# A change to a kernel

A Trainium2 kernel in raw Bass. Each change is traced through the code before it is run; then its result is given, and at the end why.

## The inputs

From the reference program:

~~~python
D_MODEL = 2048
BATCH = 1
SEQ = 512
DEPTH = 1
D_MIX = D_MODEL
SSM_WIDTH = D_MIX // 2
SSM_GROUP = 16
SSM_GROUPS = SSM_WIDTH // SSM_GROUP
SSM_STATE = 64
SSM_CHUNK = 128
DIFF_WIDTH = D_MIX // 4
DIFF_HEADS = 4
DIFF_HEAD_DIM = DIFF_WIDTH // (2 * DIFF_HEADS)
DIFF_V_DIM = 2 * DIFF_HEAD_DIM
XATTN_WIDTH = D_MIX - SSM_WIDTH - DIFF_WIDTH
XATTN_HEADS = 4
XATTN_HEAD_DIM = XATTN_WIDTH // XATTN_HEADS
MEM_TOKENS = 256
ROPE_THETA = 10000.0
Q_BLOCK = 128
NORM_EPS = 1e-6
MASK_VALUE = -1e30
_first_inputs = first_inputs
_narrow_inputs = first_inputs
CHUNK = 64
MIX_WIDTH = D_MODEL
CONV_WIDTH = MIX_WIDTH // 2
CONV_GROUPS = 16
CONV_K = 3
GLA_WIDTH = MIX_WIDTH - CONV_WIDTH
GLA_HEADS = 4
GLA_DK = GLA_WIDTH // 2
GLA_HEAD_K = GLA_DK // GLA_HEADS
GLA_HEAD_V = GLA_WIDTH // GLA_HEADS
GLA_RANK = 16
GLA_TAU = 16.0
EPS = 1e-6
SPLIT_SIZES = (CONV_WIDTH, CONV_WIDTH, CONV_WIDTH, CONV_WIDTH,
               GLA_DK, GLA_DK, GLA_WIDTH, GLA_WIDTH, GLA_RANK)
N_KV = 4
def setup_inputs(seed=0):
    out = dict(first_inputs(seed))
    for name, value in second_inputs(seed + 1).items():
        if name != "x":
            out[name + "_2"] = value
    for name, value in third_inputs(seed + 2).items():
        if name != "x":
            out[name + "_3"] = value
    return out
def setup_inputs(seed=0):
    import zlib
    import numpy as np
    out = dict(_drawn_inputs(seed))
    spreads = {}
    factors = {'norm_g_2': 8.0,
     'conv_b_2': 8.0,
     'gla_w_up_2': 8.0,
     'gla_b_gate_2': 64.0,
     'gla_norm_g_2': 49.886}
    for name, (base, spread) in spreads.items():
        noise = np.random.default_rng([zlib.crc32(name.encode()), seed]).standard_normal(out[name].shape)
        drawn = base * np.exp(spread * noise) if base else spread * noise
        out[name] = __import__('jax').numpy.asarray(drawn.astype(out[name].dtype))
    for name, factor in factors.items():
        out[name] = (out[name] * factor).astype(out[name].dtype)
    return out
~~~

## The kernel

This version passes the check below. Parts that the changes do not touch are left out, as marked.

~~~python
import concourse.bass as bass
from concourse import mybir
from contextlib import ExitStack
import math
F32 = mybir.dt.float32
F32R = mybir.dt.float32r
I32 = mybir.dt.int32
ALU = mybir.AluOpType
ACT = mybir.ActivationFunctionType
AX = mybir.AxisListType
P = 128
SEQ = 512
D = 2048
KT = D // P
TT = SEQ // P
NC = 512
EPS = 1e-6
NEG = -1e30
RING = 4
SLOT = 1024
# ... lines 21 to 32 stand in the diff
SIDE_BANKS = (3, 4, 5, 6, 7)
class Lane:
    def __init__(self, eng, sem):
        self.eng, self.sem, self.n = eng, sem, 0
# ... lines 37 to 41 left out
def wo_columns(st):
    if st[0] == "wor":
        return slice(D - 256, D)
    return slice(st[2] * NC, min((st[2] + 1) * NC, D - 256))
class Banks:
# ... lines 47 to 49 left out
        self.at, self.turn = {}, {"P": 0, "S": 0, "N": 0}
# ... lines 51 to 58 left out
        before = self.freed[b]
        self.freed[b] += releases
        self.at[stage, key] = (b, self.uses[b], before, self.freed[b])
    def bank(self, stage, key=0):
        return self.at[stage, key][0]
    def take(self, pe, stage, key=0):
        b, _, before, _ = self.at[stage, key]
        if before:
            pe.wait_ge(self.free[b], before)
    def filled(self, stage, key=0):
        b, use, _, _ = self.at[stage, key]
        return self.full[b], use
    def full_sem(self, stage, key=0):
        return self.full[self.at[stage, key][0]]
    def free_sem(self, stage, key=0):
        return self.free[self.at[stage, key][0]]
    def released(self, stage, key=0):
        b, _, _, after = self.at[stage, key]
        return self.free[b], after
    def half_released(self, stage, key=0):
        b, _, _, after = self.at[stage, key]
        return self.free[b], after - 1
# ... lines 81 to 89 left out
    for st in script:
# ... lines 91 to 100 left out
S_G, S_H, S_N = 64, 16, 64
S_W = S_G * S_H
S_L = P // S_H
S_B = SEQ // S_L
S_CG = P // S_H
S_C = S_G // S_CG
DF_H, DF_D, DF_V = 4, 64, 128
XA_H, XA_D, MEM = 4, 128, 256
# ... lines 109 to 112 left out
def block1(K):
    nc, T, ps, bk = K.nc, K.T, K.ps, K.bk
    hT, yT, X = K.A_kt, K.B_kt, K.X
    Bf, Xf = K.B, X.rearrange("p t d -> p (t d)")
    h_hi, h_lo = K.A_parts.rearrange("p (k t) -> p k t", t=SEQ), K.X_parts.rearrange("p t (k c) -> p t k c", c=P)
# ... lines 118 to 179 left out
    half = K.arena(u2_at + 3 * SEQ)("half", SEQ)
# ... lines 181 to 204 left out
        st = ("tile", 1, name, i)
# ... lines 206 to 215 left out
    K.paired_tiles[1] = ut[0:2]
# ... lines 217 to 222 left out
    K.tiles[mt[0]]["after"] += [(("m_turn", tt), k4) for tt in range(2) for k4 in range(KT // 4)]
# ... lines 224 to 244 left out
    K.mids[qt[0][1]], K.mids[qt[0][2]] = [("rope_swap", 0, 0)], [("rope_swap", 0, 1)]
# ... lines 246 to 253 left out
    at = {u: n for n, u in enumerate(units)}
# ... lines 255 to 273 left out
        K.mids[tq] = [("vturn", h)] + attention_steps(n)
        script += [tq] + attention_steps(n + 1)
        K.mids[tk] = [("rope_swap", h + 1, 0)] + p2.pop(0)
        script += [tk, ("rope", h + 1, 0)] + attention_steps(n + 2)
        K.mids[tv] = [("rope_swap", h + 1, 1)] + p2.pop(0)
        script += [tv, ("rope", h + 1, 1)] + attention_steps(n + 3)
        n += 4
    K.mids[xt[0]] = [("vturn", DF_H - 1)] + attention_steps(n)
    script += [xt[0]] + p2.pop(0) + attention_steps(n + 1)
    K.mids[xt[1]] = attention_steps(n + 2)
# ... lines 284 to 288 left out
        K.mids[t_] = attention_steps(n) if n < len(units) + 3 else []
# ... lines 290 to 296 left out
    K.mids[gs[7]] = K.mids[gs[7]] + [("ych_parts", 0)]
    K.wo_order[1] = [4, 5, 6, 7, 0, 1, 2, 3]
# ... lines 299 to 304 left out
    for st in script + [m for ms in K.mids.values() for m in ms]:
# ... lines 306 to 328 left out
    s_pre, s_par, s_tab = K.sem("norm_pre_loaded"), K.sem("b1_params"), K.sem("b1_tables")
    s_mem, s_mem_scaled = K.sem("mem_loaded"), K.sem("mem_rows_scaled")
    K.s_mem = s_mem
# ... lines 332 to 354 left out
        for tt in range(MEM // P):
# ... lines 356 to 359 left out
    K.sp_first = sp_first
    def pool_params(pool):
        n = 0
        vec_of = lambda ap: ap.rearrange("o (k p) -> p (o k)", p=P)
        with nc.allow_non_contiguous_dma(reason="small per-channel parameters"):
# ... lines 365 to 370 left out
            for dst, src in ((norm_mem, vec_of(T["norm_mem"])), (b_glu, vec_of(T["b_glu"])),
# ... lines 372 to 374 left out
                pool.dma_start(dst, src).then_inc(s_par, 16)
                n += 16
        K.par_count[1] = n
# ... lines 378 to 383 left out
        for dst, src in ((b3[0][0:64], re), (b3[0][64:128], im), (b3[1][0:64], im), (b3[1][64:128], re)):
            pool.dma_start(dst, src).then_inc(s_bc[i], 16)
        cre, cim = (T[n][0, g].rearrange("g h p -> (g h) p") for n in ("ssm_c_re", "ssm_c_im"))
        for j, src in enumerate((cre, cim, cre)):
# ... lines 388 to 398 left out
    def pool_tile(pool, st):
        _, _, name, i = st
# ... lines 401 to 406 left out
    def pool_rope_swap(pool, st):
        _, h, j = st
# ... lines 409 to 493 left out
    def pe_x_turn(pe, st):
        tt = st[1]
        for k4 in range(KT // 4):
            pe.wait_ge(s_scaled, tt * (KT // 4) + k4 + 1)
            bk.take(pe, st, k4)
            for j in range(4):
                kk = 4 * k4 + j
                mm = nc.tensor.transpose(ps(st, k4)[:, j * P:(j + 1) * P], X[:, tt, kk * P:(kk + 1) * P], K.ident[:, :])
            mm.then_inc(bk.full_sem(st, k4), 1)
    def pe_m_turn(pe, st):
        tt = st[1]
        for k4 in range(KT // 4):
            pe.wait_ge(s_mem_scaled, tt * (KT // 4) + k4 + 1)
            bk.take(pe, st, k4)
            for j in range(4):
                kk = 4 * k4 + j
# ... lines 510 to 587 left out
        for tt in range(TT):
# ... lines 589 to 639 left out
        for tt in range(TT):
# ... lines 641 to 643 left out
        _, _, name, i = st
# ... lines 645 to 695 left out
        st = ("gain_rows", 0)
# ... lines 697 to 699 left out
        tt = st[1]
        cols = slice(0, D // 2 if tt == 0 else D)
# ... lines 702 to 704 left out
        tt = st[1]
# ... lines 706 to 715 left out
        tt = st[1]
# ... lines 717 to 723 left out
        tt = st[1]
        src = ("x_turn", tt)
        for k4 in range(KT // 4):
# ... lines 727 to 746 left out
        L(nc.scalar.activation(pc_re, pc_re, ACT.Copy, scale=sgn[:, 1:2]))
        L(nc.scalar.activation(pc_im, pc_im, ACT.Copy, scale=-1.0))
# ... lines 749 to 758 left out
        nc.scalar.activation(ropeS, ang, ACT.Sin, scale=sgn[:, 2:3]).then_inc(s_sa, 1)
        nc.scalar.activation(half, ang, ACT.Sin, scale=0.5).then_inc(s_sa, 1)
# ... lines 761 to 803 left out
    def act_at_s(act, L, st):
# ... lines 805 to 812 left out
        else:
            act.wait_ge(s_score, u - 15)
            act.wait_ge(*bk.filled(("at_t", u - 2)))
            nc.scalar.activation(e4[u % 2][0][:, 0:MEM], ps(st)[:, 0:MEM], ACT.Exp, bias=mx[:, u % 2, 0:1],
                                 scale=XA_D ** -0.5, accum_out=sums[:, u % 4, 0:1]).then_inc(s_exp, 1)
# ... lines 818 to 838 left out
    K.act_wo_row[1] = K.act_row_square[1] = act_wo_row
# ... lines 840 to 854 left out
    def vec_x_rstd(vec, L, st):
        tt = st[1]
        r1 = K.rstd[:, tt:tt + 1]
        if tt == 0:
            rows = X[:, 0, D // 2:D]
# ... lines 860 to 867 left out
    def vec_x_scale(vec, L, st):
        tt = st[1]
        for c in range(D // NC):
            cols = slice(c * NC, (c + 1) * NC)
# ... lines 872 to 874 left out
    def vec_m_rstd(vec, L, st):
        tt = st[1]
# ... lines 877 to 879 left out
        for c in range(D // NC):
            cols = slice(c * NC, (c + 1) * NC)
            nc.vector.tensor_scalar(mem_rows[:, tt, cols], mem_rows[:, tt, cols], r1, None, ALU.mult).then_inc(s_mem_scaled, 1)
    def vec_x_parts(vec, L, st):
        tt = st[1]
        src = ("x_turn", tt)
        for k4 in range(KT // 4):
            vec.wait_ge(*bk.half_released(src, k4))
            nc.vector.tensor_tensor(h_lo[:, tt, 4 * k4:4 * k4 + 4, :], ps(src, k4).rearrange("p (k t) -> p k t", t=P),
                                    h_hi[:, 4 * k4:4 * k4 + 4, tt * P:(tt + 1) * P], ALU.subtract).then_inc(bk.free_sem(src, k4), 1)
    def vec_m_turn(vec, L, st):
        tt = st[1]
        if tt == 0:
            vec.wait_ge(s_par, K.par_count[1])
        for k4 in range(KT // 4):
# ... lines 895 to 919 left out
    def vec_ss_3(vec, L, st):
# ... lines 921 to 925 left out
        vec.wait_ge(s_par, K.par_count[1])
# ... lines 927 to 966 left out
    def vec_powers(vec, L, st):
# ... lines 968 to 973 left out
        for j, src in ((0, pc_re), (2, pc_im)):
            for r in range(2):
                rows = slice(64 * r, 64 * r + 64)
# ... lines 977 to 988 left out
    def vec_rope_tab(vec, L, st):
        vec.wait_ge(s_tab, 32)
        vec.wait_ge(s_par, K.par_count[1])
# ... lines 992 to 1003 left out
    def vec_sp_a(vec, L, st):
# ... lines 1005 to 1028 left out
        four = [P, S_CG, S_L, S_H]
# ... lines 1030 to 1038 left out
        four = [P, S_CG, S_L + 1, S_H]
# ... lines 1040 to 1101 left out
    def vec_rope(vec, L, st):
        _, h, j = st
# ... lines 1104 to 1114 left out
    def vec_ych_parts(vec, L, st):
        for c in range(S_C):
            vec.wait_ge(s_chi, c + 1)
            nc.vector.tensor_tensor(ych_lo[:, c, :], ych[:, c, :], ych_hi[:, c, :], ALU.subtract).then_inc(s_clo, 1)
    def vec_tile(vec, L, st):
        _, _, name, i = st
# ... lines 1121 to 1127 left out
    def vec_at_s(vec, L, st):
# ... lines 1129 to 1141 left out
        else:
# ... lines 1143 to 1145 left out
            nc.vector.tensor_reduce(m, ps(st)[:, 0:MEM], AX.X, ALU.max).then_inc(bk.free_sem(st), 1)
            vec.wait_ge(*bk.half_released(st))
# ... lines 1148 to 1204 left out
    def vec_wo_row(vec, L, st, tt):
        if st[0:3] == ("wo", 1, 0) and tt == 0:
            vec.wait_ge(s_fg, 16)
        vec.wait_ge(*bk.half_released(st, tt))
        cols = wo_columns(st)
        nc.vector.tensor_tensor(mix[:, tt, cols], ps(st, tt)[:, 0:cols.stop - cols.start], gain_post[:, cols],
                                ALU.mult).then_inc(bk.free_sem(st, tt), 1)
    K.vec_wo_row[1] = vec_wo_row
    def vec_final(vec, L, st):
        tt = st[2]
# ... lines 1215 to 1220 left out
    K.y_base[1] = K.y_count
    K.y_count += KT
    K.mix_parts[1] = (K.A_parts.rearrange("p (k t) -> p k t", t=SEQ), K.B_parts.rearrange("p (k t) -> p k t", t=SEQ))
    K.sq_junk[1], K.wo_releases[1] = junk, 2
    K.wo_src[1] = (T["w_out"][0], yT)
    K.params[1] = pool_params
# ... lines 1227 to 1230 left out
    K.mix_wait[1] = mix_wait
    def glu_waits(pe, kk):
        pe.wait_ge(s_clo, kk + 1)
# ... lines 1234 to 1241 left out
    K.stage("vec", tile1=vec_tile, x_rstd=vec_x_rstd, x_scale=vec_x_scale, x_parts=vec_x_parts, m_rstd=vec_m_rstd, m_turn=vec_m_turn, ss_1=vec_ss_1,
            ss_3=vec_ss_3, powers=vec_powers, lam=vec_lam, rope_tab=vec_rope_tab, sp_a=vec_sp_a, sp_k=vec_sp_k,
            scan=vec_scan, rope=vec_rope, ych_parts=vec_ych_parts, at_s=vec_at_s, at_w=vec_at_w, at_v=vec_at_v, at_n=vec_at_n,
            at_o=vec_at_o, final1=vec_final)
# ... lines 1246 to 1252 left out
GLA_CH = 64
GLA_NC = SEQ // GLA_CH
GLA_TAU = 16.0
def block2(K):
    nc, T, ps, bk = K.nc, K.T, K.ps, K.bk
    yT, X = K.A_kt, K.X
    h_hi = K.B_parts.rearrange("p (k t) -> p k t", t=SEQ)
    h_lo = K.X_parts.rearrange("p t (k c) -> p t k c", c=P)
# ... lines 1261 to 1274 stand in the diff
    ab = a("b2_ab", NC)
    gd = a("b2_gd", NC)
    q = a("b2_q", 2, NC)
# ... lines 1278 to 1286 left out
    a.at[0] = 6 * D + TT * P
# ... lines 1288 to 1294 left out
    fg = K.work[:, 2 * D:3 * D]
    prm = K.keep(16 + 24 + 8 + 4 + 8)
    norm_g, conv_w, conv_b = prm[:, 0:16], prm[:, 16:40], prm[:, 40:48]
    b_gate, gla_g = prm[:, 48:52], prm[:, 52:60]
    K.norm_gain[2] = (norm_g, None)
# ... lines 1300 to 1305 left out
        st = ("tile", 2, name, i)
# ... lines 1307 to 1312 left out
    K.paired_tiles[2] = [script[-1], ("tile", 2, "gk", 0)]
# ... lines 1314 to 1321 left out
        K.mids[t[3]], K.mids[t[4]] = [("gla_u", h)], [("gla_o", h)]
# ... lines 1323 to 1328 left out
    K.wo_order[2] = [4, 5, 6, 7, 0, 1, 2, 3]
    mix_at = 4 * D + P
    K.mix_early[2] = (8, K.work_parts[:, mix_at:mix_at + 8 * NC].rearrange("p (k t) -> p k t", t=SEQ))
    script += [("wo", 2, n) for n in range(4)]
    script += [("final", 2, tt) for tt in range(TT)]
    for st in script + [(n, h) for n in ("gla_u", "gla_o", "gla_t") for h in range(GLA_H)]:
# ... lines 1335 to 1344 left out
    s_par = K.sem("b2_params")
# ... lines 1346 to 1353 left out
    def pool_params(pool):
        n = 0
        with nc.allow_non_contiguous_dma(reason="small per-channel parameters"):
            for dst, src in ((norm_g, T["norm_g_2"].rearrange("o (k p) -> p (o k)", p=P)),
# ... lines 1358 to 1363 left out
                pool.dma_start(dst, src).then_inc(s_par, 16)
                n += 16
        K.par_count[2] = n
    def pool_norm(pool, st):
        _, _, tt = st
# ... lines 1369 to 1379 left out
        pool.dma_start(x_keep[tt * P:(tt + 1) * P, :], X[:, tt, :]).then_inc(s_keep[tt], 16)
    def pool_wo(pool, st):
        if st[2] == 0:
            pool.wait_ge(K.y_done, K.y_base[2] + KT)
            for tt in range(TT):
                pool.dma_start(X[:, tt, :], x_keep[tt * P:(tt + 1) * P, :]).then_inc(s_back, 16)
# ... lines 1386 to 1398 left out
        for tt in range(TT):
            mm = nc.tensor.transpose(ps(st, "t")[:, tt * P:(tt + 1) * P], kd[:, tt * P:(tt + 1) * P], K.ident[:, :])
        mm.then_inc(bk.full_sem(st, "t"), 1)
    def pe_u(pe, st):
        h = st[1]
        pe.wait_ge(*bk.released(("gla_kt", h), "t"))
        for half in range(2):
            pe.wait_ge(*bk.released(("tile", 2, "gv", h), half))
        for half in range(2):
            for par in range(2):
                bk.take(pe, st, (half, par))
                for j in range(2):
                    tt = 2 * half + j
                    rows = slice(par * GLA_CH, (par + 1) * GLA_CH)
# ... lines 1413 to 1419 left out
        for half in range(2):
# ... lines 1421 to 1429 left out
        for half in range(2):
# ... lines 1431 to 1436 left out
    def act_tile(act, L, st):
        _, _, name, i = st
# ... lines 1439 to 1477 left out
    def act_gate(act, L, st):
        h = st[1]
        if h == 0:
            act.wait_ge(s_par, K.par_count[2])
        act.wait_ge(*bk.filled(st, "x"))
        nc.scalar.activation(ab[:, :], ps(st, "x"), ACT.Abs, bias=b_gate[:, h:h + 1]).then_inc(bk.free_sem(st, "x"), 1)
        act.wait_ge(*bk.half_released(st, "x"))
# ... lines 1485 to 1488 left out
        nc.scalar.activation(mn[:, :], mn[:, :], ACT.Exp, scale=1.0 / GLA_TAU).then_inc(s_act, 1)
        nc.scalar.activation(dec[:, :], bcum[:, GLA_CH - 1::GLA_CH], ACT.Exp, scale=1.0 / GLA_TAU).then_inc(s_act, 1)
# ... lines 1491 to 1496 left out
    def act_o(act, L, st):
# ... lines 1498 to 1500 left out
        for half in range(2):
# ... lines 1502 to 1510 left out
        nc.scalar.activation(o_root[:, :], o_ss[:, :], ACT.Sqrt, scale=1.0 / GLA_VD, bias=K.eps[:, 0:1]).then_inc(s_act, 1)
    def vec_tile(vec, L, st):
        _, _, name, i = st
        b = ps(st)
        if name == "cc":
            vec.wait_ge(*bk.filled(st))
            vec.wait_ge(*bk.released(("tile", 2, "ch", i)))
            if i == 0:
                L(nc.vector.memset(tmp_u[:, :, 0:2], 0.0))
                vec.wait_ge(s_par, K.par_count[2])
# ... lines 1521 to 1540 left out
    def vec_gate(vec, L, st):
        h = st[1]
        if h == 0:
            vec.wait_ge(s_par, K.par_count[2])
        vec.wait_ge(*bk.half_released(st, "x"))
# ... lines 1546 to 1554 left out
        nc.vector.tensor_tensor(mn.rearrange("p (c l) -> p c l", l=GLA_CH),
                                b3[:, :, GLA_CH - 1:GLA_CH].to_broadcast([P, GLA_NC, GLA_CH]), b3,
                                ALU.subtract).then_inc(s_vec, 1)
# ... lines 1558 to 1587 left out
        for half in range(2):
# ... lines 1589 to 1603 left out
    def vec_wo_row(vec, L, st, tt):
# ... lines 1605 to 1608 left out
        whole = K.work[:, tt * NC:tt * NC + c.stop - c.start]
# ... lines 1610 to 1612 left out
        nc.vector.tensor_tensor(whole, ps(st, tt)[:, 0:c.stop - c.start], X[:, tt, c], ALU.add).then_inc(bk.free_sem(st, tt), 1)
        vec.wait_ge(*bk.released(st, tt))
        nc.vector.tensor_tensor(X[:, tt, c], whole, fg[:, c], ALU.mult).then_inc(s_scaled, 1)
    K.vec_wo_row[2] = vec_wo_row
    def act_square_whole(act, st, tt):
        act.wait_ge(*bk.released(st, tt))
        c = wo_columns(st)
        K.act_square(act, st, tt, K.work[:, tt * NC:tt * NC + c.stop - c.start])
    def act_square_scaled(act, st, tt):
        act.wait_ge(s_scaled, TT * (st[2] if st[0] == "wo" else 4) + tt + 1)
        K.act_square(act, st, tt, X[:, tt, wo_columns(st)], second=True)
    def act_wo_row(act, st, tt):
        act_square_whole(act, st, tt)
        act_square_scaled(act, st, tt)
# ... lines 1627 to 1633 stand in the diff
    K.y_base[2] = K.y_count
    K.mix_wait[2] = lambda act, g: act.wait_ge(K.y_done, K.y_base[2] + (8 if g >= 4 else KT))
    K.y_count += 16
    K.params[2] = pool_params
    K.stage("pool", norm2=pool_norm, wo2=pool_wo)
    K.wait_gain[2] = lambda vec: vec.wait_ge(s_par, K.par_count[2])
    K.stage("pe", gla_gate=pe_gate, gla_kt=pe_kt, gla_u=pe_u, gla_o=pe_o, gla_t=pe_ot)
    K.stage("act", tile2=act_tile, gla_gate=act_gate, gla_kt=act_kt, gla_o=act_o)
    K.stage("vec", tile2=vec_tile, gla_gate=vec_gate, gla_u=vec_u, gla_n=vec_n, gla_t=vec_t, final2=vec_final)
    K.wo_src[2] = (T["w_out_2"][0], yT)
# ... lines 1644 to 1650 left out
N_CMP = (SEQ - C_LEN) // C_STEP + 1
# ... lines 1652 to 1660 left out
def modulation(K):
    nc, T, ps, bk = K.nc, K.T, K.ps, K.bk
    cT, sc = K.keep(KT), K.keep(KT)
    b_ada, mod = K.keep(3 * KT), K.keep(3 * KT)
    K.mod = mod
# ... lines 1666 to 1670 left out
    K.s_mod = s_mod = K.sem("modulation_ready")
# ... lines 1672 to 1675 left out
    def pool_ada(pool, st):
        _, part, kp = st
# ... lines 1678 to 1688 left out
    def vec_ada(vec, L, st):
        _, part, kp = st
# ... lines 1691 to 1719 left out
    for st in ada_stages():
        if st[0] == "ada_sum":
            K.uses[st] = [(0, "S", 1)]
    K.c_params = pool_params
# ... lines 1724 to 1727 left out
def block3(K):
    nc, T, ps, bk = K.nc, K.T, K.ps, K.bk
    yT, X = K.B_kt, K.X
    h_hi = K.A_parts.rearrange("p (k t) -> p k t", t=SEQ)
    lo_at = (WORK - D * 2) // 32 * 32
    h_lo = tuple(r.rearrange("p (k t) -> p k t", t=SEQ) for r in (K.B_parts[:, 0:2 * D], K.work_parts[:, lo_at:lo_at + 2 * D]))
    h_lo_f32 = tuple(r.rearrange("p (k t) -> p k t", t=SEQ) for r in (K.B[:, 0:2 * D], K.work[:, lo_at:lo_at + 2 * D]))
    def norm_parts(k4, tt):
        at = (slice(None), slice(4 * (k4 % 2), 4 * (k4 % 2) + 4), slice(tt * P, (tt + 1) * P))
        return h_hi[:, 4 * k4:4 * k4 + 4, tt * P:(tt + 1) * P], h_lo_f32[k4 // 2][at], h_lo[k4 // 2][at]
    K.norm_parts[3] = norm_parts
    K.norm_gain_wait[3] = lambda act, tt: act.wait_ge(s_bq, 1)
# ... lines 1740 to 1747 left out
    K.norm_gain[3] = (gain, K.mod[:, 0:KT])
# ... lines 1749 to 1784 left out
    rows = K.arena(0, Xf)
# ... lines 1786 to 1799 left out
    K.mix_early[3] = (8, K.work_parts[:, early_at:early_at + 6 * SEQ].rearrange("p (k t) -> p k t", t=SEQ))
# ... lines 1801 to 1815 left out
        st = ("tile", 3, name, i)
# ... lines 1817 to 1832 left out
    K.paired_tiles[3] = [script[-1], ("tile", 3, "kvc", 0)]
# ... lines 1834 to 1868 left out
    for st in [s_ for part in phase for s_ in part]:
# ... lines 1870 to 1886 left out
    K.wo_order[3] = [4, 5, 6, 7, 0, 1, 2, 3]
    K.wo_mids[3, 0] = {0: [num[3]], 2: [tr[3], ("mix_parts", 3, 3)], 4: [("wo_gate", 3, n) for n in range(4)]}
# ... lines 1889 to 1898 left out
    for st in script + late:
# ... lines 1900 to 1918 left out
    s_par = K.sem("b3_params")
    s_tab = K.sem("b3_tables")
    s_keep, s_back = K.sem("x_kept"), K.sem("x_back")
# ... lines 1922 to 1945 left out
    s_hn = K.sem("head_normed")
# ... lines 1947 to 1950 left out
    def pool_params(pool):
# ... lines 1952 to 1962 left out
        for name, lo, hi in (("ksw", "ks", "kw"), ("kvc", "kc", "vc"), ("vv", "vs", "vw")):
# ... lines 1964 to 1967 left out
        with nc.allow_non_contiguous_dma(reason="small per-channel parameters"):
            for dst, src in loads:
                pool.dma_start(dst, src).then_inc(s_par, 16)
                n += 16
        K.par_count[3] = n
    def pool_norm(pool, st):
        _, blk, tt = st
# ... lines 1975 to 1982 left out
        pool.dma_start(x_keep[tt * P:(tt + 1) * P, :], X[:, tt, :]).then_inc(s_keep, 16)
    def pool_tile(pool, st):
        _, _, name, i = st
# ... lines 1986 to 2011 left out
    def pool_tables(pool, st):
        pool.wait_ge(*bk.filled(("norm", 3, TT - 1), KT // 4 - 1))
        for dst, src in tables:
            pool.dma_start(dst, src).then_inc(s_tab, 16)
    n_tab = 16 * len(tables)
    def pool_wo(pool, st):
        if st[2] == 0:
            pool.wait_ge(K.y_done, K.y_base[3] + KT)
            pool.wait_ge(s_keep, 16 * TT)
            for tt in range(TT):
                pool.dma_start(X[:, tt, :], x_keep[tt * P:(tt + 1) * P, :]).then_inc(s_back, 16)
            pool.dma_start(K.work[:, 2 * D:3 * D], T["final_g_3"].partition_broadcast(P)).then_inc(s_fg, 16)
        for n in {1: [0], 2: [1], 3: [2, 3]}.get(st[2], []):
            group = ("wo", 3, n)
            cols = wo_columns(group)
# ... lines 2027 to 2032 left out
    def pe_turn(pe, st):
        _, name, i = st
# ... lines 2035 to 2037 left out
        for tt in range(TT):
# ... lines 2039 to 2078 left out
        n, st = (N_G + 1) * N_CMP, ("cmp", 0)
# ... lines 2080 to 2158 left out
        rows = slice(32 * qb, 32 * qb + N_CMP)
# ... lines 2160 to 2179 left out
        hi, lo = (w.rearrange("p (m k e) -> p m k e", m=2, k=2) for w in K.slot_parts(st))
# ... lines 2181 to 2208 left out
        for tt in range(TT):
# ... lines 2210 to 2213 left out
    after = [[(0, slice(0, 3 * P))], [(1, slice(0, 2 * P)), (2, slice(2 * P, 3 * P))]]
# ... lines 2215 to 2218 left out
        at = after[part][b - part][1].start + (tt - b - 1) * P
# ... lines 2220 to 2226 left out
        for tt in range(TT):
# ... lines 2228 to 2241 left out
        _, _, name, i = st
# ... lines 2243 to 2292 left out
    def act_turn(act, L, st):
        _, name, i = st
# ... lines 2295 to 2299 left out
        rows = ps(st).rearrange("p (t c) -> p t c", c=P)
# ... lines 2301 to 2326 left out
        n, st = N_G * N_CMP, ("cmp", 0)
# ... lines 2328 to 2383 left out
    def act_ml_qk(act, L, st):
        h = st[1]
        for key, dst, sc in (("q", mq, 1.0), ("k", mk, M_HD ** -0.5)):
            for e in range(2):
# ... lines 2388 to 2390 left out
                nc.scalar.activation(dst[:, e, :], ps(st, (key, e)), ACT.Copy, scale=sc).then_inc(bk.free_sem(st, (key, e)), 1)
# ... lines 2392 to 2406 left out
    def wait_gain(vec):
        vec.wait_ge(s_par, K.par_count[3])
# ... lines 2409 to 2412 left out
    def vec_tile(vec, L, st):
        _, _, name, i = st
# ... lines 2415 to 2452 left out
    def vec_mg_rows(vec, L, st):
        r = slice(0, M_H)
        vec.wait_ge(*bk.half_released(st, "f"))
        vec.wait_ge(s_keep, 16 * TT)
        vec.wait_ge(*bk.filled(("norm", 3, TT - 1), KT // 4 - 1))
# ... lines 2458 to 2467 left out
        nc.vector.tensor_tensor(ra[r, :], ps(st, "i")[r, :], rb[r, :], ALU.subtract).then_inc(bk.free_sem(st, "i"), 1)
# ... lines 2469 to 2620 left out
    def vec_ml_n(vec, L, st):
# ... lines 2622 to 2640 left out
        for tt in range(TT):
# ... lines 2642 to 2644 left out
            nc.vector.tensor_scalar(hbuf[:, tt, :], hbuf[:, tt, :], mv2[:, tt, 0:1], mv2[:, tt, 1:2], ALU.subtract,
                                    ALU.mult).then_inc(s_hn, 1)
        vec.wait_ge(s_hn, TT * (h + 1))
# ... lines 2648 to 2679 left out
    def vec_wo_row(vec, L, st, tt):
# ... lines 2681 to 2689 left out
        nc.vector.tensor_tensor(X[:, tt, c], X[:, tt, c], t, ALU.add).then_inc(bk.free_sem(st, tt), 1)
# ... lines 2691 to 2701 left out
    def act_final(act, L, st):
# ... lines 2703 to 2705 left out
        nc.scalar.activation(X[:, tt, 0:LEFT], X[:, tt, 0:LEFT], ACT.Copy, scale=K.rstd_out[:, tt:tt + 1]).then_inc(K.s_left, 1)
# ... lines 2707 to 2747 left out
    def vec_xc_parts(vec, L, st):
        h = st[1]
        vec.wait_ge(s_xc_hi, h + 1)
        nc.vector.tensor_tensor(xc_lo, xc[:, 2 * (h % 2):2 * (h % 2) + 2, :], xc_hi, ALU.subtract).then_inc(s_xc_lo, 1)
# ... lines 2752 to 2759 left out
class Kit:
    def __init__(self, nc, ctx, T):
        self.nc, self.ctx, self.T = nc, ctx, T
        self.at = {"pe": {}, "act": {}, "vec": {}, "pool": {}}
        self.uses, self.tiles, self.params = {}, {}, {}
        self.norm_gain, self.par_count, self.wo_src = {}, {}, {}
        self.y_base, self.y_count = {}, 0
        self.split_slots = ["wo", "wor"]
# ... lines 2768 to 2773 stand in the diff
        self.wo_mids, self.mids, self.wo_order, self.mix_wait, self.mix_src, self.mix_early = {}, {}, {}, {}, {}, {}
    def keep(self, *dims):
        n = math.prod(dims)
# ... lines 2777 to 2784 left out
    def arena(self, start=0, base=None):
        at = [start]
        region = self.work if base is None else base
# ... lines 2788 to 2801 left out
    def tile(self, st, srcs, mode, w, act, n, kt=KT, bias=None, after=(), releases=1, lo=None,
             lo_from=0, full=None):
        self.tiles[st] = dict(srcs=srcs, mode=mode, w=w, act=act, n=n, kt=kt, bias=bias, after=list(after),
                              releases=releases, lo=lo, per=SLOT // max(w, P), lo_from=lo_from, full=full, pool="P", beside=None, by_k=None, by_pair=None)
# ... lines 2806 to 2809 left out
    def after_norm(self, st, blk, rows=TT):
        self.tiles[st]["after"] += [(("norm", blk, tt), k4) for tt in range(rows) for k4 in range(KT // 4)]
def build(nc, T, out, blocks):
    with ExitStack() as ctx:
# ... lines 2814 to 2820 left out
        X, K.X_parts = K.rounded("X", TT, D)
        K.X = X
        ring, ring_lo = K.rounded("ring", RING, SLOT)
        ring_hi = K.sb("ring_hi", RING, SLOT, dt=F32R)
        K.work, K.work_parts = K.rounded("work", WORK)
        K.ident = K.sb("ident", P)
        K.ones = K.sb("ones", P)
        K.reset = K.sb("reset", SEQ)
        K.eps = K.sb("eps", 1)
        K.rstd = K.sb("rstd", TT)
# ... lines 2831 to 2837 stand in the diff
        K.rstd_out = K.sb("rstd_out", TT)
        banks = [ctx.enter_context(nc.psum_tensor(f"bank{i}", [P, NC], F32)) for i in range(8)]
        full = [K.sem(f"bank{i}_full") for i in range(8)]
        free = [K.sem(f"bank{i}_free") for i in range(8)]
# ... lines 2842 to 2849 left out
        K.s_hn = s_hn = K.sem("normed_rows_ready")
# ... lines 2851 to 2877 left out
        def act_in_square(act, st):
            _, blk, tt = st
# ... lines 2880 to 2883 left out
        def act_root(act, st):
            kind, _, tt = st
# ... lines 2886 to 2888 left out
        def vec_ms(vec, L, st):
            kind, blk, tt = st
            if kind == "row_ms":
                r = K.rstd_out[:, tt:tt + 1]
                vec.wait_ge(s_sq, K.square_no["first", ("wor", blk), tt])
                L(nc.vector.tensor_reduce(r, K.sq[:, tt:tt + 1, :], AX.X, ALU.add))
# ... lines 2895 to 2901 left out
            else:
                out = K.rstd_out[:, tt:tt + 1]
                vec.wait_ge(s_sq, K.square_no["second", ("wor", 2), tt])
                L(nc.vector.tensor_reduce(r, K.sq_2[:, tt:tt + 1, :], AX.X, ALU.add))
# ... lines 2906 to 2909 left out
        def vec_recip(vec, L, st):
            kind, blk, tt = st
            out = K.rstd_out[:, tt:tt + 1]
            r = out if kind == "row_recip" else K.rstd[:, tt:tt + 1]
            vec.wait_ge(s_brt, root_no["row_root" if kind == "row_recip" else "in_root", blk, tt] + 1)
# ... lines 2915 to 2925 stand in the diff
            part = block_of[b](K)
            if b == 2 and 3 in blocks:
                modulation(K)
                K.modulated = True
                part = deal(part, ada_stages())
            script += part
        def ending(blk, nxt):
            kinds = {"W": ("wor", blk), "E": ("row_square", blk), "Z": ("row_square_2", blk), "V": ("row_add", blk), "M": ("row_ms", blk),
                     "S": ("row_root", blk), "R": ("row_recip", blk), "F": ("final", blk), "Q": ("in_square", nxt), "m": ("in_ms", nxt),
                     "s": ("in_root", nxt), "d": ("in_scale", nxt), "T": ("norm", nxt), "G": ("norm_gain", nxt), "P": ("norm_lo", nxt)}
            by_tile = {"a": "split_hi", "b": "split_lo", "H": "pair"}
            out = []
            for w in LAST_COLUMNS[nxt].split():
                n = tuple(int(c) for c in w[1:])
                out.append(kinds[w[0]] + n if w[0] in kinds else (by_tile[w[0]], K.paired_tiles[nxt][n[0]], n[1]))
            return out
        for blk, nxt in zip(blocks, blocks[1:] + [None]):
            script = [st for st in script if st[0:2] not in (("final", blk), ("norm", nxt))]
            at = script.index(("wo", blk, 3)) + 1
            script[at:at] = ending(blk, nxt)
        in_order = lambda *kinds: {st: n for n, st in enumerate([st for st in script if st[0] in kinds])}
        scaled_no = in_order("in_scale")
        ms_no, root_no, recip_no = in_order("row_ms", "in_ms"), in_order("row_root", "in_root"), in_order("row_recip", "in_scale")
# ... lines 2949 to 3041 left out
        for n, (st, sub) in enumerate(slots):
# ... lines 3043 to 3062 left out
            else:
                w = K.wo_src[st[1]][0]
                cols = wo_columns(st)
# ... lines 3066 to 3092 left out
        def columns(ap, kk, tt=None):
            if isinstance(ap, tuple):
                ap, kk = ap[kk // 8], kk % 8
# ... lines 3096 to 3098 left out
        def row_pair(ap, kk, pair):
            if isinstance(ap, tuple):
                ap, kk = ap[kk // 8], kk % 8
# ... lines 3102 to 3106 left out
        def _(sp):
            sp.dma_start(K.ident[:, :], T["c_ident"]).then_inc(K.s_const, 16)
            K.sp_first(sp)
            for tt in range(2):
                sp.dma_start(X[:, tt, :], T["x"][0, tt * P:(tt + 1) * P, :]).then_inc(s_x[tt], 16)
            for n, (i, dmas, _) in enumerate(loads):
                if n in (2, 4):
                    tt = 1 + n // 2
                    sp.dma_start(X[:, tt, :], T["x"][0, tt * P:(tt + 1) * P, :]).then_inc(s_x[tt], 16)
# ... lines 3116 to 3122 left out
            for tt in range(TT):
                sp.wait_ge(K.x_done, x_total - TT + tt + 1)
                sp.wait_ge(K.s_left, tt + 1)
                sp.dma_start(out[0, tt * P:(tt + 1) * P, :], X[:, tt, :]).then_inc(s_out, 16)
            sp.wait_ge(s_out, 16 * TT)
        @block.gpsimd
        def _(pool):
# ... lines 3130 to 3133 left out
            for st in script:
                if st[0] == "params":
                    K.params[st[1]](pool)
                elif st[0] == "norm":
# ... lines 3138 to 3143 left out
        def _(pe):
            pe.wait_ge(K.s_const, const_total)
            pe.wait_ge(s_made, 2)
            for st in script:
                if st in inner:
                    continue
# ... lines 3150 to 3163 stand in the diff
                    t = K.tiles[st]
                    assert t["mode"] == "T" and t["bias"] is None and st not in K.mids and not t.get("wait")
                    for dep in t["after"]:
                        if dep[0][2] // 2 == pair:
# ... lines 3168 to 3171 left out
                    for sub in range(subs):
                        pe.wait_ge(s_lo, split_no[st, sub] + 1)
                        hi, lo = slot_view[st, sub](ring_hi), slot_view[st, sub](ring_lo)
                        for j in range(per):
                            kk = sub * per + j
                            if t["by_pair"]:
                                t["by_pair"](pe, kk, pair)
                            passes = [(hi, t["act"]), (hi, t["lo"]), (lo, t["act"])]
                            if t["beside"] is not None:
                                both = slot_both[st, sub](ring_hi)
                                passes = [(both, t["act"]), (both, t["lo"])]
                            for n, (wp, ap) in enumerate(passes):
                                mm = nc.tensor.matmul(K.ps(st)[0:t["w"] + (t["beside"] or 0), 2 * pair * P:2 * (pair + 1) * P], lhsT=wp[:, j, :],
                                                      rhs=row_pair(ap, kk, pair), start=pair == 0 and kk == 0 and n == 0,
                                                      stop=pair == 1 and kk == t["kt"] - 1 and n == len(passes) - 1, skip_group_check=True)
# ... lines 3187 to 3192 left out
                elif st[0] == "tile":
# ... lines 3194 to 3205 left out
                    for sub in range(subs):
                        split = is_split(st, sub)
                        if split:
                            pe.wait_ge(s_lo, split_no[st, sub] + 1)
                            hi, lo = slot_view[st, sub](ring_hi), slot_view[st, sub](ring_lo)
                        else:
                            pe.wait_ge(*K.slot_loaded(st, sub))
                            hi = slot_view[st, sub](ring)
                        for j in range(per):
                            kk = sub * per + j
# ... lines 3216 to 3245 left out
                elif st[0] == "wo":
                    _, blk, n = st
# ... lines 3248 to 3250 left out
                    cols, subs = wo_columns(st), slot_subs(st)
                    width, deep = cols.stop - cols.start, KT // subs
                    for sub in range(subs):
# ... lines 3254 to 3257 left out
                        hi, lo = slot_view[st, sub](ring_hi), slot_view[st, sub](ring_lo)
                        for j in range(deep):
                            kk, no = deep * at + j, deep * sub + j
                            yhi = mix_upper(blk, slice(kk, kk + 1))[:, 0]
                            for tt in range(TT):
                                rows = slice(tt * P, (tt + 1) * P)
# ... lines 3264 to 3274 left out
                elif st[0] == "wor":
                    _, blk, tt, half = st
                    ylo = K.mix_parts[blk][1]
                    key, rows, owner = st[0:2], slice(tt * P, (tt + 1) * P), ("wor", blk, 0, 0)
                    if half == 0:
                        bk.take(pe, key, tt)
                    for sub in (2 * half, 2 * half + 1):
                        pe.wait_ge(s_lo, split_no[owner, sub] + 1)
                        hi, lo = slot_view[owner, sub](ring_hi), slot_view[owner, sub](ring_lo)
                        for j in range(4):
                            kk = 4 * sub + j
# ... lines 3286 to 3297 left out
        def _(act):
# ... lines 3299 to 3302 left out
            for st in script:
# ... lines 3304 to 3314 left out
                elif st[0] == "norm_gain":
                    _, blk, tt, h = st
                    gain, shift = K.norm_gain[blk]
                    if h == 0:
                        K.norm_gain_wait[blk](act, tt)
                    src = ("norm", blk, tt)
                    for k4 in (2 * h, 2 * h + 1):
                        act.wait_ge(*bk.filled(src, k4))
                        whole = K.norm_parts[blk](k4, tt)[1]
                        for j in range(4):
                            kk = 4 * k4 + j
# ... lines 3326 to 3336 left out
                elif st[0] == "mix_parts":
                    _, blk, g = st
# ... lines 3339 to 3345 left out
        def _(vec):
# ... lines 3347 to 3350 left out
            for st in script:
# ... lines 3352 to 3358 left out
                elif st[0] in ("row_recip", "in_scale"):
                    vec_recip(vec, L, st)
                elif st[0] == "norm_lo":
                    _, blk, tt, h = st
                    src = ("norm", blk, tt)
# ... lines 3364 to 3369 stand in the diff
                        L.settle()
                        nc.vector.tensor_tensor(lo, whole, hi, ALU.subtract).then_inc(bk.free_sem(src, k4), 1)
                elif st[0] in ("split", "split_lo"):
                    key = st[1:]
                    vec.wait_ge(s_hi, split_no[key] + 1)
                    lo = slot_beside[key](ring_hi) if key in slot_beside else slot_view[key](ring_lo)
                    nc.vector.tensor_tensor(lo, slot_view[key](ring), slot_view[key](ring_hi), ALU.subtract).then_inc(s_lo, 1)
                elif st[0] == "mix_parts":
                    _, blk, g = st
                    vec.wait_ge(s_yhi, mix_upto[st])
                    for two, src in mix_src(blk, g):
                        nc.vector.tensor_tensor(K.mix_parts[blk][1][:, two, :], src, mix_upper(blk, two), ALU.subtract).then_inc(s_ylo, 1)
# ... lines 3382 to 3416 left out
~~~

## The check

Each version is built for the chip and then run in the instruction-level simulator with its race detector on. The run must end, and the outputs must be finite and agree with the reference within bounds. A version can fail by a data race, a semaphore race, a deadlock, NaN or inf, wrong values, a read of memory that it has not written, or a refusal by the build. The simulator fills memory that was never written with NaN and refuses most reads of bytes that still belong to an earlier tile.

## Change 1, to the kernel above

~~~diff
--- before.py
+++ after.py
@@ -21,12 +21,12 @@
 TURN_BANKS = ((4, 5, 6, 7), (0, 1, 4, 5), (6, 7, 0, 1), (4, 5, 6, 7))
 PAIR_TILE_BANKS = (3, 2)
 LAST_COLUMNS = {
-    2: """W00 W10 W01 W11 E0 V0 M0 S0 R0 F0 W20 E1 V1 Q0 M1 W21 S1 m0 R1 s0 F1 W30 E2 d0 Q1 V2 M2 T00 S2 m1 R2 s1 F2 G00 W31
-          P00 a00 Q2 T01 d1 E3 m2 b00 G01 V3 T10 M3 P01 G10 T11 P10 s2 G11 d2 P11 T20 S3 a01 a10 T21 a11 R3 b01 F3 H00 b10 Q3
-          b11 m3 s3 G20 d3 P20 T30 G21 P21 T31 G30 H10 P30 G31 P31 H01 H11""",
-    3: """W00 W10 W01 W11 V0 E0 Z0 M0 S0 R0 m0 W20 V1 s0 E1 d0 Z1 M1 S1 R1 m1 T00 s1 d1 G00 T10 P00 T01 G10 W21 F0 G01 P10 W30
-          P01 V2 W31 E2 Z2 M2 S2 R2 m2 a00 T11 V3 s2 E3 d2 G11 M3 b00 T20 P11 T21 S3 a01 a10 b01 F1 F2 a11 H00 Z3 R3 b10 G20
-          m3 b11 s3 G21 d3 P20 T30 G30 P21 T31 P30 H10 G31 F3 P31 H01 H11""",
+    2: """W00 W10 W01 E0 M0 V0 S0 R0 W11 W20 E1 F0 M1 V1 S1 Q0 R1 F1 m0 s0 Q1 d0 m1 W21 E2 M2 T00 W30 V2 S2 R2 G00 s1 W31
+          F2 Q2 E3 T01 d1 P00 G01 V3 m2 T10 s2 M3 P01 T11 S3 a00 G10 d2 R3 b00 T20 a01 F3 a10 b01 P10 G11 Q3 P11 T21 m3 s3
+          H00 G20 b10 a11 d3 P20 T30 G21 T31 G30 b11 G31 P21 P30 H10 P31 H01 H11""",
+    3: """W00 W10 W01 W11 V0 E0 Z0 M0 m0 S0 s0 R0 V1 W20 d0 Z1 T00 E1 M1 m1 S1 s1 G00 R1 d1 W21 P00 V2 T10 G10 T01 F0 P10
+          E2 Z2 M2 m2 W30 G01 S2 W31 P01 T11 R2 a00 V3 s2 d2 G11 Z3 P11 a01 E3 a10 M3 b00 S3 T20 T21 G20 m3 b01 a11 s3 R3
+          b10 H00 P20 d3 T30 T31 G21 G30 b11 H10 P21 P30 G31 P31 F1 H01 F2 H11 F3""",
     None: """W00 W10 W01 W11 V0 E0 M0 S0 R0 F0 W20 V1 E1 M1 S1 R1 F1 W21 W30 V2 E2 M2 S2 R2 F2 W31 V3 E3 M3 S3 R3 F3"""}
 PROJ_BANKS = (0, 1, 2)
 PAIR_BANKS = (0, 1)
@@ -1261,14 +1261,24 @@
     x_keep = nc.dram_tensor("x_keep_2", (SEQ, D), F32).ap()
     s_keep = [K.sem(f"x_rows{tt}_kept_2") for tt in range(TT)]
     s_back = K.sem("x_back_2")
-    h_whole = K.X.rearrange("p t (k c) -> p t k c", c=P)
     def norm_parts(k4, tt):
         four = slice(4 * k4, 4 * k4 + 4)
-        return h_hi[:, four, tt * P:(tt + 1) * P], h_whole[:, tt, four, :], h_lo[:, tt, four, :]
-    def norm_gain_wait(act, tt):
-        act.wait_ge(s_par, K.par_count[2])
-        act.wait_ge(s_keep[tt], 16)
-    K.norm_parts[2], K.norm_gain_wait[2] = norm_parts, norm_gain_wait
+        hi = h_hi[:, four, tt * P:(tt + 1) * P]
+        return hi, hi, h_lo[:, tt, four, :]
+    K.norm_parts[2] = norm_parts
+    K.norm_gain_wait[2] = lambda act, tt: act.wait_ge(s_par, K.par_count[2])
+    def norm_lo(vec, src, k4):
+        tt = src[2]
+        if k4 == 0:
+            vec.wait_ge(s_keep[tt], 16)
+        vec.wait_ge(*bk.half_released(src, k4))
+        hi, _, lo = norm_parts(k4, tt)
+        for j in range(4):
+            kk = 4 * k4 + j
+            ins = nc.vector.scalar_tensor_tensor(lo[:, j, :], ps(src, k4)[:, j * P:(j + 1) * P], norm_g[:, kk:kk + 1], hi[:, j, :],
+                                                 ALU.mult, ALU.subtract)
+        ins.then_inc(bk.free_sem(src, k4), 1)
+    K.norm_lo[2] = norm_lo
     a = K.arena()
     v = a("b2_v", 2, TT, GLA_VD)
     r = a("b2_r", 2, 2, NC)
@@ -1627,7 +1637,6 @@
     K.act_wo_row[2], K.act_row_square[2], K.act_row_square_2[2] = act_wo_row, act_square_whole, act_square_scaled
     def vec_final(vec, L, st):
         tt = st[2]
-        vec.wait_ge(*bk.filled(("norm", 3, tt), KT // 4 - 1))
         nc.vector.tensor_scalar(X[:, tt, :], X[:, tt, :], K.rstd_out[:, tt:tt + 1], None, ALU.mult).then_inc(K.x_done, 1)
     K.sq_junk[2] = K.hn[:, 1, :].rearrange("p (a c) -> p a c", c=NC)
     K.mix_parts[2] = (K.B_parts.rearrange("p (k t) -> p k t", t=SEQ), K.A_parts.rearrange("p (k t) -> p k t", t=SEQ))
@@ -2768,6 +2777,7 @@
         self.slot_src, self.slot_count, self.slot_used = {}, {"wo": 8}, {}
         self.const_loads, self.wait_gain, self.par_at = [], {}, 0
         self.sp_start, self.mix_parts, self.norm_parts, self.norm_gain_wait = [], {}, {}, {}
+        self.norm_lo = {}
         self.sq_junk, self.wo_releases = {}, {}
         self.act_wo_row, self.vec_wo_row, self.split_at = {}, {}, {}
         self.act_row_square, self.act_row_square_2, self.square_no, self.paired_tiles = {}, {}, {}, {}
@@ -2831,7 +2841,8 @@
         K.blocks, K.modulated = list(blocks), False
         K.par = K.sb("par", PAR)
         K.hn = K.work[:, 0:2 * D].rearrange("p (a d) -> p a d", d=D)
-        K.row_scale = {nxt: K.work[:, at:at + TT * P].rearrange("p (t c) -> p t c", c=P) for nxt, at in ((2, 6 * D), (3, 3 * D))}
+        K.scaled_rows = {2: lambda tt: K.work[:, tt * D:(tt + 1) * D],
+                         3: lambda tt: K.work[:, (3 * D, 6 * D + P)[tt % 2]:(3 * D, 6 * D + P)[tt % 2] + D]}
         K.sq = K.sb("square_sums", TT, SUMS)
         K.sq_2 = K.work[:, 4 * D:4 * D + TT * SUMS].rearrange("p (t n) -> p t n", n=SUMS)
         K.out_squared = K.work[:, 4 * D + TT * SUMS:4 * D + TT * SUMS + TT]
@@ -2915,11 +2926,15 @@
             nc.vector.reciprocal(r, r).then_inc(s_brstd, 1)
             vec.wait_ge(s_brstd, recip_no[st] + 1)
             if kind == "in_scale":
-                scale = K.row_scale[blk][:, tt, :]
-                if blk == 2:
-                    nc.vector.tensor_scalar(scale, K.ident[:, :], r, None, ALU.mult).then_inc(s_hn, 1)
-                else:
-                    nc.vector.tensor_scalar(scale, K.ident[:, :], r, out, ALU.mult, ALU.mult).then_inc(s_hn, 1)
+                if blk == 3 and tt >= 2:
+                    vec.wait_ge(*bk.filled(("norm", 3, tt - 2), KT // 4 - 1))
+                for half in range(2):
+                    cols = slice(half * D // 2, (half + 1) * D // 2)
+                    rows = K.scaled_rows[blk](tt)[:, cols]
+                    if blk == 2:
+                        nc.vector.tensor_scalar(rows, X[:, tt, cols], r, None, ALU.mult).then_inc(s_hn, 1)
+                    else:
+                        nc.vector.tensor_scalar(rows, X[:, tt, cols], r, out, ALU.mult, ALU.mult).then_inc(s_hn, 1)
         block_of = BLOCKS
         script = []
         for b in blocks:
@@ -3150,14 +3165,13 @@
                 if st[0] == "norm":
                     _, blk, tt, half = st
                     st = st[0:3]
-                    if half == 0:
-                        pe.wait_ge(s_hn, scaled_no["in_scale", blk, tt] + 1)
+                    pe.wait_ge(s_hn, 2 * scaled_no["in_scale", blk, tt] + half + 1)
+                    rows = K.scaled_rows[blk](tt)
                     for k4 in (2 * half, 2 * half + 1):
                         bk.take(pe, st, k4)
                         for j in range(4):
                             kk = 4 * k4 + j
-                            mm = nc.tensor.matmul(K.ps(st, k4)[:, j * P:(j + 1) * P], lhsT=X[:, tt, kk * P:(kk + 1) * P],
-                                                  rhs=K.row_scale[st[1]][:, tt, :], start=True, stop=True)
+                            mm = nc.tensor.transpose(K.ps(st, k4)[:, j * P:(j + 1) * P], rows[:, kk * P:(kk + 1) * P], K.ident[:, :])
                         mm.then_inc(bk.full_sem(st, k4), 1)
                 elif st[0] == "pair":
                     _, st, pair = st
@@ -3364,6 +3378,9 @@
                     if tt == 0 and h == 0:
                         K.wait_gain[blk](vec)
                     for k4 in (2 * h, 2 * h + 1):
+                        if blk in K.norm_lo:
+                            K.norm_lo[blk](vec, src, k4)
+                            continue
                         hi, whole, lo = K.norm_parts[blk](k4, tt)
                         vec.wait_ge(*bk.half_released(src, k4))
                         L(nc.vector.tensor_copy(hi, whole))
~~~

### Trace

1. Hunks in order.
 - `LAST_COLUMNS`: reorders the ending scripts before blocks 2 and 3. W, V, E, Z, M, S, R, F, Q, m, s, d, T, G, P and the tile letters all move on PE, ACT and VectorE. It touches `rstd_out`, `rstd`, `sq`, `sq_2`, X, `work` and the PSUM turns.
 - block2 norm: `hi` becomes its own `whole`. A new `norm_lo` reads PSUM, `norm_g` and `hi`, and writes `h_lo` (in `X_parts`). The `s_keep[tt]` wait moves from ACT to VectorE.
 - `vec_final` of block 2 loses its wait on `("norm", 3, tt)`.
 - Kit gains a `norm_lo` dict.
 - `row_scale` becomes `scaled_rows`: `work[tt*D]` for block 2; 3D and 6D+P by parity for block 3.
 - `in_scale` writes 2048 scaled columns in two halves, with two `s_hn` increments.
 - PE norm: matmul against a diagonal becomes a transpose of scaled rows, with a new `s_hn` count.
 - The vec `norm_lo` stage dispatches to `K.norm_lo`.

2. `s_hn` counts. Each `in_scale` increments twice. PE waits `2 * scaled_no + half + 1`. First item: 1 then 2. Second tile (number 1): 3 then 4. The last of eight (number 7): 15 then 16. Half 0 of PE reads k4 0 and 1, columns 0 to 1023, which is what the first increment covers. The producer is one in-order VectorE stream. The counts close.

3. Transpose legality. Output is [128,128] fp32 in PSUM, input is an fp32 slice of `work`, and the identity is `K.ident`. `pe_x_turn` uses the same form with fp32 X, and the Trainium skill says that TensorE transposes write the input dtype to PSUM. This closes.

4. `norm_lo` for block 2. Does it read `hi` before ACT wrote it? `vec.wait_ge(*bk.half_released(src, k4))` precedes it, and that is the level just below the final release, which ACT's gain gives. The operand mix is one PSUM tensor, one pointer scalar and one SBUF tensor, so only one tensor comes from PSUM, as the Trainium skill's PSUM page requires. All start at partition 0. Only the fourth instruction increments; VectorE is a strict FIFO. `norm_g` is covered by `K.wait_gain[blk](vec)` at tt 0, h 0.
 `h_lo` overwrites X rows, so the store to `x_keep` must be complete: `vec.wait_ge(s_keep[tt], 16)` at k4 0 covers it. The other reader of X[:, tt] is `in_scale`, on VectorE and earlier; the `half_released` wait covers it, since ACT's gain waits for PE's transposes, which wait on `s_hn`. Q on ACT reads X too, but m waits on its squares before d. This closes.

5. `scaled_rows` for block 2 occupies 0 to 4D, 8192 words. Block 2's arena starts at 0 (`b2_v` is 2×4×256 words). In 0 to 4D its writers wait on banks that PE fills after the transposes, in program order. Before that, block 1's ending uses `mix`, `junk` and `gain_post`, whose placement is left out, as is the Q output. In the list F0 precedes d0, F1 precedes d1, F2 precedes d2 and F3 precedes d3, which would suit `mix[:, tt]` at `work[tt*D]`. Nothing printed decides it.

6. `scaled_rows` for block 3: 3D..4D is 6144 to 8191, and 6D+P..7D+P is 12416 to 14463. Block 2's `fg` is 2D..3D, `sq_2` starts at 4D, and `mix_early[2]` covers 4D+P to 6D+P, so 8320 to 12415. They abut without overlap. The half of block 3's `h_lo` that lies in `work` starts at `(WORK - D*2)//32*32`; WORK is left out.
 Reuse: d2 waits for the last turn bank of tile 0, which requires T00 and T01. The list has T01 before d2. For d3, T10 and T11 both precede it. PE progress for T01 needs d0 only. This closes.

7. The removed wait in block 2's `vec_final`. It guarded PE's read of X rows. PE now reads `work`. F0 follows d0, and F1, F2, F3 follow d1, d2, d3 on VectorE. The `Z` square on ACT reads X[:, tt], but m waits on `s_sq` of "second" before d. The wait is no longer needed.

8. The block 3 list in detail. Old tile 0: `M0 S0 R0 m0 ... s0 ... d0`. New: `M0 m0 S0 s0 R0 ... d0`. The other tiles: new `M1 m1 S1 s1 ... R1`, `M2 m2 ... S2 ... R2 ... s2`, `M3 ... S3 ... m3 ... s3 R3`. So m moved from after R to before R in all four tiles. Does m need R?
 `vec_ms` for m of block 3 begins `out = K.rstd_out[:, tt:tt + 1]`, waits for the second squares and reduces `sq_2` into `r`. M reduces the first squares into the same `K.rstd_out[:, tt:tt + 1]`, and `vec_recip` for R inverts that column in place. So `out` is not yet inverted after M, and holds 1/rms only after S and R. The consuming lines of m are left out, but `out` is bound in this branch just before the reduction, and `K.out_squared` exists as a separate buffer. The second input norm is the mean of (X·out)², so the sum in `r` needs the factor `out`² with `out` inverted.
 `in_scale` still applies `r, out, ALU.mult, ALU.mult`, so the algebra that requires a true 1/rms in `r` is unchanged, and no hunk edits `vec_ms`.

9. Ordering of that read. S0 on ACT has its counter through `ms_no`, in which M0 and m0 have separate numbers; the natural release for S0 is M0's. R0 takes `rstd_out` as the root's result (`r = out if kind == "row_recip"`) after `root_no`, so S0 leaves its root in that column. In the old order R0 waited for S0's root before m0 ran on the same VectorE queue. In the new order m0 on VectorE reads `out` while S0 on ACT, freed by M0, may write it. VectorE and ACT are unsynchronised except by semaphores, as the Trainium skill states, and the printed lines show no wait that joins m0 and S0. For tile 3, `S3 ... m3` precedes R3 too. That is an unordered read against a write of one column.

10. Could m use the uninverted value instead? Then `out_squared` would be a reciprocal of the mean, and a read before S0 would still meet S0's in-place root. An `out_squared` filled inside M, with `out` unused in m, would escape; those lines are not printed.

11. List 2: `m0 s0` for block 2 use only `K.rstd`, and the F-before-d order holds. Here m follows F and Q for each tile: `F1 m0 s0 Q1 d0 m1`, `Q3 ... m3`. No fault shows.

12. Weighing. Counts, transposes, `norm_lo` and the removed wait close. The strongest fault is the reordering in the list for block 3: m reads `rstd_out` before R and beside S's write. The detector would meet that as a data race before wrong values reach the output comparison. If the hidden lines happen to order it, wrong values would follow from a non-inverted `out`, unless m does not depend on `out`, in which case the version passes. The forecast is a data race, with moderate certainty.

Verdict before the run: it fails with a data race (chance of passing: 36 in 100).

### Result

The version failed with a data race.

~~~text
RaceCondition: Single-core race (core 0)
READ(rstd_out) without proper synchronization with prior op WRITE(rstd_out) which is Activation instruction #789, but this READ is only synchronized with Activation instructions through #788.
Prior Instruction I-19653 : ACT Activation wait:S[mean_squares_of_all_ready]>=9 out=[dt.float32@rstd_out_set:[[4, 128], [1, 1]]] in=[dt.float32@rstd_out_set:[[4, 128], [1, 1]], 0, 1, 0] func=ActivationFunctionType.Sqrt  update:S[roots_ready]++1
Current Instruction I-23911 : DVE TensorScalarPtr out=[dt.float32@work_set+8212:[[18968, 128], [1, 1]]] in=[dt.float32@rstd_out_set:[[4, 128], [1, 1]], dt.float32@rstd_out_set:[[4, 128], [1, 1]], 0.00048828125] op0=AluOpType.mult reverse0=False op1=AluOpType.mult reverse1=False apply_transpose=False is_tensor_scalar_addr=False is_scalar_tensor_tensor=False is_tensor_tensor_scan=False negate_second_output=False  update:S[vec_step]++1
~~~

## Trying a fix

Step 9 found this, on the reordering in step 8. ACT #789 is the in-place `Sqrt` of `rstd_out`; the DVE instruction multiplies that column by itself and 1/2048, likely into `out_squared`, synchronised only through #788. Each m needs R's inverse, so it must follow R.

~~~diff
--- before.py
+++ after.py
@@ -25,6 +25,6 @@
           F2 Q2 E3 T01 d1 P00 G01 V3 m2 T10 s2 M3 P01 T11 S3 a00 G10 d2 R3 b00 T20 a01 F3 a10 b01 P10 G11 Q3 P11 T21 m3 s3
           H00 G20 b10 a11 d3 P20 T30 G21 T31 G30 b11 G31 P21 P30 H10 P31 H01 H11""",
-    3: """W00 W10 W01 W11 V0 E0 Z0 M0 m0 S0 s0 R0 V1 W20 d0 Z1 T00 E1 M1 m1 S1 s1 G00 R1 d1 W21 P00 V2 T10 G10 T01 F0 P10
-          E2 Z2 M2 m2 W30 G01 S2 W31 P01 T11 R2 a00 V3 s2 d2 G11 Z3 P11 a01 E3 a10 M3 b00 S3 T20 T21 G20 m3 b01 a11 s3 R3
+    3: """W00 W10 W01 W11 V0 E0 Z0 M0 S0 R0 m0 s0 V1 W20 d0 Z1 T00 E1 M1 S1 R1 m1 s1 G00 d1 W21 P00 V2 T10 G10 T01 F0 P10
+          E2 Z2 M2 W30 G01 S2 W31 P01 T11 R2 m2 a00 V3 s2 d2 G11 Z3 P11 a01 E3 a10 M3 b00 S3 T20 T21 G20 R3 m3 b01 a11 s3
           b10 H00 P20 d3 T30 T31 G21 G30 b11 H10 P21 P30 G31 P31 F1 H01 F2 H11 F3""",
     None: """W00 W10 W01 W11 V0 E0 M0 S0 R0 F0 W20 V1 E1 M1 S1 R1 F1 W21 W30 V2 E2 M2 S2 R2 F2 W31 V3 E3 M3 S3 R3 F3"""}
~~~

In every tile R now waits for S's root and inverts the column before m reads it, and s and d still follow m. The numbers in `ms_no`, `root_no` and `recip_no` are taken from the script, so they follow the list. Each wait still points to an earlier entry for M, S, R, m, s and d, so no cycle appears among them. The remaining risk is the rest of the new order, such as Z1 before E1 and Z3 before E3, whose square counts are not printed. Chance of passing: 80 in 100.

The patched version passed the check.

The run confirms that putting R before m in all four tiles of block 3's list clears the race; the patched version was not run on a chip. The patch cures the fault. "Each wait still points to an earlier entry" is a guess, since many waits are left out. The patch brings back R's place before m, which the kernel had before change 1.

## Why change 1 failed

The deciding rule, stated in step 9, is that engines synchronise only through semaphores. Before the change the protection was `vec.wait_ge(s_brt, root_no[...] + 1)` in `vec_recip`: R stood before m on the same VectorE queue, so m inherited that wait and read the reciprocal. A chip is harmed: even a lucky order reads a column that R has not yet inverted.

The trace in hindsight. The forecast was right. Steps 8 and 9 decided it. In step 9 "the natural release for S0 is M0's" is borne out by the message's wait for 9: eight M and m entries in the ending before block 2, then `M0`. The message also settles the doubt of step 10: m does read `out`.

Step 6 is false in "PE progress for T01 needs d0 only": the PE code also runs `bk.take(pe, st, k4)` before each group, so freed banks are needed too, and T10, which stands before T01 on PE, waits for d1. T01 still stands before d2 in the list, and so does d1.

Step 8's use of `out` inside m rested on left-out lines, inferred from its binding there. Step 4's "m waits on its squares" for Q and step 11's "use only `K.rstd`" rest on left-out lines as well.

To carry over. When a stage list is reordered, check for each moved stage which earlier stage on its engine carried the cross-engine wait for a value it reads or bytes it overwrites, and keep that wait ahead of it, here `R` for the `rstd_out` column that `m` squares.
